# A change to a kernel

A Trainium2 kernel in Tile. Each change is traced through the code before it is run; then its result is given, and at the end why.

## The inputs

From the reference program:

~~~python
D_MODEL = 2048
BATCH = 1
SEQ = 1024
DEPTH = 1
D_MIX = D_MODEL
POOL_WIDTH = D_MIX // 2
SSM_WIDTH = D_MIX - POOL_WIDTH
POOL_WINDOWS = (2, 4, 8, 16)
N_POOL_GROUPS = len(POOL_WINDOWS)
POOL_GROUP = POOL_WIDTH // N_POOL_GROUPS
SSM_GROUP = 16
N_SSM_GROUPS = SSM_WIDTH // SSM_GROUP
SSM_STATE = 64
PLE_DIM = 256
EPS = 1e-6
DT_MIN = 1e-3
DT_MAX = 1e-1
A_RE_MAX = -1e-4
kernel_name = "hybrid_pool_s5_parallel_heads"
_drawn_inputs = setup_inputs
def setup_inputs(seed: int = 0) -> dict:
    key = jax.random.key(seed)
    ks = jax.random.split(key, 20)
    f32 = jnp.float32
    n = lambda k, shape, s: jax.random.normal(k, shape, f32) * s
    x = jax.random.normal(ks[0], (BATCH, SEQ, D_MODEL), f32)
    p = jax.random.normal(ks[1], (DEPTH, BATCH, SEQ, PLE_DIM), f32)
    norm_gain = 1.0 + n(ks[2], (DEPTH, D_MODEL), 0.02)
    w_in = n(ks[3], (DEPTH, D_MODEL, 2 * D_MIX), D_MODEL ** -0.5)
    w_pool = n(ks[4], (DEPTH, N_POOL_GROUPS, POOL_GROUP, POOL_GROUP), POOL_GROUP ** -0.5)
    pool_scale = 1.0 + n(ks[5], (DEPTH, POOL_WIDTH), 0.02)
    a_re = -0.5 + n(ks[6], (DEPTH, N_SSM_GROUPS, SSM_STATE), 0.01)
    a_im = (math.pi * jnp.arange(SSM_STATE, dtype=f32))[None, None, :] + n(
        ks[7], (DEPTH, N_SSM_GROUPS, SSM_STATE), 0.01)
    log_dt = jax.random.uniform(ks[8], (DEPTH, N_SSM_GROUPS), f32,
                                math.log(DT_MIN), math.log(DT_MAX))
    b_scale = (2.0 * SSM_GROUP) ** -0.5
    b_re = n(ks[9], (DEPTH, N_SSM_GROUPS, SSM_STATE, SSM_GROUP), b_scale)
    b_im = n(ks[10], (DEPTH, N_SSM_GROUPS, SSM_STATE, SSM_GROUP), b_scale)
    c_scale = SSM_STATE ** -0.5
    c_re = n(ks[11], (DEPTH, N_SSM_GROUPS, SSM_GROUP, SSM_STATE), c_scale)
    c_im = n(ks[12], (DEPTH, N_SSM_GROUPS, SSM_GROUP, SSM_STATE), c_scale)
    d_skip = n(ks[13], (DEPTH, SSM_WIDTH), 1.0)
    w_glu = n(ks[14], (DEPTH, SSM_WIDTH, 2 * SSM_WIDTH), SSM_WIDTH ** -0.5)
    w_out = n(ks[15], (DEPTH, D_MIX, D_MODEL), D_MIX ** -0.5)
    w_ple = n(ks[16], (DEPTH, PLE_DIM, D_MODEL), PLE_DIM ** -0.5)
    w_ple_gate = n(ks[17], (DEPTH, D_MODEL, D_MODEL), D_MODEL ** -0.5)
    final_gain = 1.0 + n(ks[18], (D_MODEL,), 0.02)
    return {"x": x, "p": p, "norm_gain": norm_gain, "w_in": w_in, "w_pool": w_pool,
            "pool_scale": pool_scale, "a_re": a_re, "a_im": a_im, "log_dt": log_dt,
            "b_re": b_re, "b_im": b_im, "c_re": c_re, "c_im": c_im, "d_skip": d_skip,
            "w_glu": w_glu, "w_out": w_out, "w_ple": w_ple, "w_ple_gate": w_ple_gate,
            "final_gain": final_gain}
def setup_inputs(seed=0):
    import zlib
    import numpy as np
    out = dict(_drawn_inputs(seed))
    spreads = {}
    factors = {'norm_gain': 5.666,
     'pool_scale': 22.026,
     'a_re': 64.0,
     'a_im': 41.92,
     'log_dt': 42.184,
     'b_re': 58.896,
     'b_im': 58.88,
     'c_re': 59.28,
     'c_im': 58.264,
     'final_gain': 8.054,
     'p': 7.946,
     'w_ple': 7.938,
     'w_ple_gate': 8.0}
    for name, (base, spread) in spreads.items():
        noise = np.random.default_rng([zlib.crc32(name.encode()), seed]).standard_normal(out[name].shape)
        drawn = base * np.exp(spread * noise) if base else spread * noise
        out[name] = __import__('jax').numpy.asarray(drawn.astype(out[name].dtype))
    for name, factor in factors.items():
        out[name] = (out[name] * factor).astype(out[name].dtype)
    return out
~~~

## The kernel

This version passes the check below. Parts that the changes do not touch are left out, as marked.

~~~python
from contextlib import ExitStack
import concourse.bass as bass
import concourse.tile as tile
from concourse import mybir
from concourse._compat import with_exitstack
from concourse.masks import make_identity
F32 = mybir.dt.float32
F32R = mybir.dt.float32r
I32 = mybir.dt.int32
AF = mybir.ActivationFunctionType
ALU = mybir.AluOpType
PSUM = bass.MemoryType.PSUM
DRAM = bass.MemoryType.DRAM
P = 128
L = 1024
HT = 512
D = 2048
KD = D // P
W = 1024
KW = W // P
G = 64
N = 64
C = 16
T = 8
NC = L // T
EPS = 1e-6
A_RE_MAX = -1e-4
MAGIC = 12582912.0
NW = 6
@with_exitstack
def hybrid_trunk(ctx: ExitStack, tc: tile.TileContext, x, p, norm_gain, w_in, w_pool, pool_scale,
                 a_re, a_im, log_dt, b_re, b_im, c_re, c_im, d_skip, w_glu, w_out, w_ple,
                 w_ple_gate, final_gain, out):
    nc = tc.nc
    sp = nc.sync
    dve = nc.vector
    act = nc.scalar
    pool = nc.gpsimd
    pe = nc.tensor
    x = x[0]
    p = p[0, 0]
    out = out[0]
    w_in = w_in[0].rearrange("(k p) c -> p k c", p=P)
    w_pool = w_pool[0]
# ... lines 45 to 48 left out
    cst = ctx.enter_context(tc.tile_pool(name="cst", bufs=1))
    s_p = ctx.enter_context(tc.tile_pool(name="s_p", bufs=32))
    q_p = ctx.enter_context(tc.tile_pool(name="q_p", bufs=2))
    r_p = ctx.enter_context(tc.tile_pool(name="r_p", bufs=3))
    w_p = ctx.enter_context(tc.tile_pool(name="w_p", bufs=NW))
    st_p = ctx.enter_context(tc.tile_pool(name="st_p", bufs=11))
    mm_p = ctx.enter_context(tc.tile_pool(name="mm_p", bufs=4, space=PSUM))
    aux_p = ctx.enter_context(tc.tile_pool(name="aux_p", bufs=4, space=PSUM))
    dr = ctx.enter_context(tc.tile_pool(name="dr", bufs=1, space=DRAM))
    ctx.enter_context(tc.manual_schedule())
    xT_d = dr.tile([D, L], F32, name="xT_d")
    u_d = dr.tile([W, T, NC], F32, name="u_d")
    g_d = dr.tile([W, T, NC], F32, name="g_d")
    sg_d = dr.tile([W, L], F32, name="sg_d")
    pg_d = dr.tile([W, L], F32, name="pg_d")
    ya_d = dr.tile([W, L], F32, name="ya_d")
    h_d = dr.tile([D, L], F32, name="h_d")
    B_d = dr.tile([P, G, P], F32, name="B_d")
    L_d = dr.tile([P, G, P], F32, name="L_d")
    K_d = dr.tile([G * C * P + P], F32, name="K_d")
    def st(dt=F32, shape=(P, HT), name="st"):
        return st_p.tile(list(shape), dt, tag="st", name=name)
    def slot(name):
        return s_p.tile([P, 2, HT], F32R, tag="S", name=name)
    def aux(name="aux"):
        return aux_p.tile([P, HT], F32, tag="aux", name=name)
    def f(ap):
        return ap.bitcast(F32)
    def tt(eng, o, a, b, op):
        eng.tensor_tensor(out=o, in0=a, in1=b, op=op)
    def ts(eng, o, a, s1, op0, s2=None, op1=None):
        if op1 is None:
            eng.tensor_scalar(out=o, in0=a, scalar1=s1, scalar2=None, op0=op0)
        else:
            eng.tensor_scalar(out=o, in0=a, scalar1=s1, scalar2=s2, op0=op0, op1=op1)
    def stt(o, a, s, b, op0, op1):
        dve.scalar_tensor_tensor(out=o, in0=a, scalar=s, in1=b, op0=op0, op1=op1)
    par = st(name="par")[0:40, 0:P]
    sp.dma_start(out=par[0:16], in_=norm_gain[0].rearrange("(k p) -> k p", p=P))
    sp.dma_start(out=par[16:32], in_=final_gain.rearrange("(k p) -> k p", p=P))
    sp.dma_start(out=par[32:40], in_=pool_scale[0].rearrange("(k p) -> k p", p=P))
    ident = cst.tile([P, P], F32, name="ident")
    make_identity(nc, ident)
    ones = cst.tile([P, P], F32, name="ones")
    dve.memset(ones, 1.0)
    inv = cst.tile([P, 16], F32, name="inv")
    for i in range(16):
        pool.memset(inv[:, i:i + 1], 1.0 / (i + 1))
    sgn = cst.tile([P, 2], F32, name="sgn")
    pool.memset(sgn[0:64, 0:1], -1.0)
    pool.memset(sgn[64:128, 0:1], 1.0)
    pool.memset(sgn[0:64, 1:2], 1.0)
    pool.memset(sgn[64:128, 1:2], -1.0)
    mhalf = cst.tile([P, 4], F32, name="mhalf")
    pool.memset(mhalf, -0.5)
    AR = cst.tile([P, 64], F32, name="AR")
    AI = cst.tile([P, 64], F32, name="AI")
    AR2 = cst.tile([P, 64], F32, name="AR2")
    AI2 = cst.tile([P, 64], F32, name="AI2")
    tA = cst.tile([P, 64], F32, name="tA")
    tB = cst.tile([P, 64], F32, name="tB")
    dT = cst.tile([16, G], F32, name="dT")
    parT = cst.tile([P, 40], F32, name="parT")
    mask = cst.tile([P, T], F32, name="mask")
    mk = st(name="mk")[0:T, 0:P]
    pool.memset(mk, 0.0)
    for i in range(T):
        pool.memset(mk.rearrange("p (c i) -> p c i", i=T)[0:T - i, :, i], 1.0)
    rstd = cst.tile([P, L], F32, tag="rs", name="rstd")
    ssq = cst.tile([P, 2, 4, 8], F32, name="ssq")
    rs4 = cst.tile([P, 2, 4], F32, name="rs4")
    chunks = []
    steps = []
    def chunk(ap, nk):
        chunks.append({"ap": ap, "nk": nk, "raw": None, "last": None})
        return len(chunks) - 1
    def step(ch, kk, mats, pre=(), post=()):
        chunks[ch]["last"] = len(steps)
        steps.append({"ch": ch, "kk": kk, "mats": mats, "pre": list(pre), "post": list(post),
                      "w": None, "nw": 1, "dur": 1.28 * len(mats)})
    def wide_step(ch, mats, post=()):
        if ch is not None:
            chunks[ch]["last"] = len(steps)
        steps.append({"ch": ch, "kk": None, "mats": mats, "pre": [], "post": list(post),
                      "w": None, "nw": 0 if ch is None else 2, "dur": 0.64 * len(mats)})
    acts = {}
    banks = {}
    bg = []
    clock = [0.0, 0.0]
    late = []
    def store(o, i, n=1):
        late.append([n, o, i])
    def emit_stores(every=False):
        for e in list(late):
            e[0] -= 1
            if e[0] < 0 or every:
                late.remove(e)
                sp.dma_start(out=e[1], in_=e[2])
    def load(c):
        ch = chunks[c]
        ch["raw"] = r_p.tile([P, 4, P], F32, tag="raw", name="raw")
        o = ch["raw"][:, 0:ch["nk"]]
        if len(ch["ap"].shape) == 2:
            o = o.rearrange("p a c -> p (a c)")
        sp.dma_start(out=o, in_=ch["ap"])
    def split(s):
        sd = steps[s]
        if sd["ch"] is None:
            return
        if sd["kk"] is None:
            raw = chunks[sd["ch"]]["raw"].rearrange("p a c -> p (a c)")
            sd["w"] = split_wide(raw)
            return
        raw = chunks[sd["ch"]]["raw"][:, sd["kk"]:sd["kk"] + 2]
        w = w_p.tile([P, 2, 2, P], F32R, tag="w", name="w")
        act.copy(out=w[:, 0], in_=raw)
        tt(dve, w[:, 1], raw, f(w[:, 0]), ALU.subtract)
        sd["w"] = w
    def split_wide(raw):
        hi, lo = (w_p.tile([P, 2, 2, P], F32R, tag="w", name="w").rearrange(
            "p a b c -> p (a b c)") for _ in range(2))
        act.copy(out=hi, in_=raw)
        tt(dve, lo, raw, f(hi), ALU.subtract)
        return hi, lo
    def run_mats(s):
        sd = steps[s]
        w = sd["w"]
        if sd["kk"] is None:
            for key, new, ak, cols, wk, start, stop in sd["mats"]:
                if start:
                    banks[key] = new()
                hi, lo = w or acts[wk]
                a = acts[ak]
                for j, (ai, b) in enumerate(((0, hi), (0, lo), (1, hi))):
                    pe.matmul(out=banks[key], lhsT=a[:, ai, cols], rhs=b, start=start and j == 0,
                              stop=stop and j == 2)
            return
        for key, ks, start, stop in sd["mats"]:
            if start:
                banks[key] = mm_p.tile([P, HT], F32, tag="mm", name="mm")
        for i in range(2):
            for j, (wi, ai) in enumerate(((0, 0), (0, 1), (1, 0))):
                for key, ks, start, stop in sd["mats"]:
                    a = acts[ks[i]]
                    pe.matmul(out=banks[key], lhsT=w[:, wi, i], rhs=a[:, ai],
                              start=start and i == 0 and j == 0, stop=stop and i == 1 and j == 2)
    SA = 4
    state = {"split": 0, "load": 0}
    def emit_loads():
        while state["load"] < len(chunks):
            c = state["load"]
            if c >= 3 and chunks[c - 3]["last"] >= state["split"]:
                return
            load(c)
            state["load"] += 1
    def emit(s):
        emit_loads()
        emit_stores()
        while (state["split"] <= min(s + SA, len(steps) - 1)
               and sum(d["nw"] for d in steps[s:state["split"] + 1]) <= NW):
            split(state["split"])
            state["split"] += 1
        sd = steps[s]
        for fn in sd["pre"]:
            fn()
        while clock[1] <= clock[0]:
            for g in list(bg):
                if next(g, "end") == "end":
                    bg.remove(g)
            clock[1] += 2.56
        run_mats(s)
        clock[0] += sd["dur"]
        for fn in sd["post"]:
            fn()
        sd["w"] = None
    def block(wap, ks, halves, akey, bkey, post):
        n = len(ks)
        for c0 in range(0, n, 4):
            nk = min(4, n - c0)
            ch = chunk(wap[:, c0:c0 + nk], nk)
            for kk in range(0, nk, 2):
                k = c0 + kk
                mats = [((bkey, h), [(akey(ks[k + i]), h) for i in range(2)], k == 0, k + 2 == n)
                        for h in halves]
                last = k + 2 == n
                step(ch, kk, mats, post=[(lambda h=h: post(h)) for h in halves] if last else ())
    xq = {}
    def x_load(h, j):
        if h and j < 6:
            xq[h, j] = s_p.tile([P, 4, 256], F32, tag="S", name="xs")
        else:
            if j % 4 == 0 or (h and j == 6):
                xq["t"] = q_p.tile([P, 4, 4, 256], F32, tag="Q", name="xq")
            xq[h, j] = xq["t"][:, j % 4]
        sp.dma_start(out=xq[h, j],
                     in_=x[h * HT:(h + 1) * HT, j * 256:(j + 1) * 256].rearrange(
                         "(t q) c -> q t c", q=P))
    def x_proc(h, j):
        xr = xq.pop((h, j))
        for d in range(2):
            k = 2 * j + d
            b = aux()
            for i in range(4):
                pe.transpose(b[:, i * P:(i + 1) * P], xr[:, i, d * P:(d + 1) * P], ident)
            xt = st(name="xt")
            act.copy(out=xt, in_=b)
            sl = slot("hn")
            acts[("hn", k), h] = sl
            ts(dve, sl[:, 0], xt, parT[:, k:k + 1], ALU.mult)
            stt(sl[:, 1], xt, parT[:, k:k + 1], f(sl[:, 0]), ALU.mult, ALU.subtract)
            store(xT_d[k * P:(k + 1) * P, h * HT:(h + 1) * HT], xt, 2)
        junk = st(name="junk")
        for i in range(4):
            act.activation(out=junk[:, 0:256], in_=xr[:, i], func=AF.Square,
                           accum_out=ssq[:, h, i, j:j + 1])
    def x_rstd_a(h):
        dve.tensor_reduce(out=rs4[:, h], in_=ssq[:, h], axis=mybir.AxisListType.X, op=ALU.add)
        ts(dve, rs4[:, h], rs4[:, h], 1.0 / D, ALU.mult, EPS, ALU.add)
        tt(pool, rs4[:, h], rs4[:, h], mhalf, ALU.pow)
    def x_rstd_d(h):
        dg = st(name="dg")
        for i in range(4):
            ts(dve, dg[:, i * P:(i + 1) * P], ident, rs4[:, h, i:i + 1], ALU.mult)
        xq["dg", h] = dg
    def x_rstd_b(h):
        b = aux()
        dg = xq.pop(("dg", h))
        for i in range(4):
            pe.matmul(out=b[:, i * P:(i + 1) * P], lhsT=ones, rhs=dg[:, i * P:(i + 1) * P],
                      start=True, stop=True)
        act.copy(out=rstd[:, h * HT:(h + 1) * HT], in_=b)
    def rs(h):
        return rstd[:, h * HT:(h + 1) * HT]
    def u_post(mb):
        def post(h):
            o = st(name="u")
            b = banks.pop((("u", mb), h))
            tt(dve, o.rearrange("p (t k) -> p k t", t=T), b.rearrange("p (k t) -> p k t", t=T),
               rs(h).rearrange("p (k t) -> p k t", t=T), ALU.mult)
            store(u_d[mb * P:(mb + 1) * P, :, h * 64:(h + 1) * 64],
                  o.rearrange("p (t k) -> p t k", t=T))
        return post
    def gate_post(nm, mb, dst):
        def post(h):
            a = st(name="ga")
            b = banks.pop(((nm, mb), h))
            tt(dve, a, b, rs(h), ALU.mult)
            s = st(name="gs")
            act.activation(out=s, in_=a, func=AF.Sigmoid)
            tt(pool if nm == "sg" else dve, s, s, a, ALU.mult)
            store(dst[mb * P:(mb + 1) * P, h * HT:(h + 1) * HT], s, 2)
        return post
    def hn_key(k):
        return ("hn", k)
    ALLK = list(range(KD))
    def in_cols(col):
        return w_in[:, :, col * P:(col + 1) * P]
    NH = 3
    for h in range(2):
        for c0 in range(0, KD, 4):
            chs = [chunk(in_cols(16 + mb)[:, c0:c0 + 4], 4) for mb in range(NH)]
            order = [(kk, mb) for kk in (0, 2) for mb in range(NH)]
            if c0 in (4, 8):
                order.sort(key=lambda a: a[1])
            for kk, mb in order:
                k = c0 + kk
                step(chs[mb], kk, [((("u", mb), h), [(("hn", k), h), (("hn", k + 1), h)],
                                    k == 0, k + 2 == KD)],
                     post=[lambda mb=mb, h=h: u_post(mb)(h)] if k + 2 == KD else ())
    for j in range(8):
        at = max(0, 3 * j - 4)
        steps[at]["pre"].append(lambda j=j: x_proc(0, j))
    for j in range(8):
        at = 3 * j + 3
        steps[at]["pre"].insert(0, lambda j=j: x_load(1, j))
        steps[at + 13]["pre"].append(lambda j=j: x_proc(1, j))
    steps[18]["pre"].append(lambda: x_rstd_a(0))
    steps[20]["pre"].append(lambda: x_rstd_d(0))
    steps[21]["pre"].append(lambda: x_rstd_b(0))
    steps[39]["pre"].append(lambda: x_rstd_a(1))
    steps[41]["pre"].append(lambda: x_rstd_d(1))
    steps[42]["pre"].append(lambda: x_rstd_b(1))
    for mb in range(NH, KW):
        block(in_cols(16 + mb), ALLK, (0, 1), hn_key, ("u", mb), u_post(mb))
    pr = {}
    def wait(n):
        for _ in range(n):
            yield
    def both(*gens):
        gens = list(gens)
        while gens:
            gens = [g for g in gens if next(g, "end") != "end"]
            yield
    def ss_prep():
        qa = q_p.tile([P, 4096], F32, tag="Q", name="qa")
        qb = q_p.tile([P, 4096], F32, tag="Q", name="qb")
        PR = qa[:, 0:576].rearrange("p (i g) -> p i g", i=9)
        PI = qa[:, 576:1152].rearrange("p (i g) -> p i g", i=9)
# ... lines 347 to 355 left out
        for j in range(2):
            sp.dma_start(out=nav[:, 0, j], in_=a_re[0])
            sp.dma_start(out=nav[:, 1, j], in_=a_im[0])
        sp.dma_start(out=na[0:64, 256:272], in_=d_skip[0].rearrange("(g c) -> g c", c=C))
        sp.dma_start(out=tmp[:, 0], in_=log_dt[0].partition_broadcast(P))
        nb = qb[0:64, 0:2048].rearrange("g (q c) -> g q c", c=C)
        for r, src in enumerate((b_re, b_im)):
            sp.dma_start(out=qb[0:64, r * 1024:(r + 1) * 1024],
                         in_=src[0].rearrange("g n c -> g (n c)"))
        yield
# ... lines 366 to 368 left out
        for r in range(2):
            pe.transpose(b[:, r * 64:(r + 1) * 64], na[0:64, r * 128:(r + 1) * 128],
                         ident[0:64, 0:64])
        pe.transpose(b[0:16, 128:192], na[0:64, 256:272], ident[0:64, 0:64])
        LR, LI, DT, MG, AN, K_, R_, E_, S_, CO, QR, QI, X1, X2 = (tmp[:, i] for i in range(1, 15))
        dve.tensor_copy(out=dT, in_=b[0:16, 128:192])
        ts(dve, LR, b[:, 0:64], A_RE_MAX, ALU.min)
        dve.tensor_copy(out=LI, in_=b[:, 64:128])
        for j in range(2):
            b = aux()
            for c in range(8):
                pe.transpose(b[:, c * 64:(c + 1) * 64], nb[:, :, 8 * j + c], ident[0:64, 0:64])
            bv = b.rearrange("p (c g) -> p g c", c=8)
            sl = slice(8 * j, 8 * j + 8)
            act.copy(out=pr["L1"][:, :, sl], in_=bv)
            dve.tensor_copy(out=pr["L2"][0:64, :, sl], in_=bv[64:128])
            dve.tensor_copy(out=pr["L2"][64:128, :, sl], in_=bv[0:64])
            yield
        def exp(o, a):
            ts(pool, R_, a, -87.0, ALU.max, 88.0, ALU.min)
            ts(pool, K_, R_, 1.4426950408889634, ALU.mult, MAGIC, ALU.add)
            ts(pool, K_, K_, MAGIC, ALU.subtract)
            for v in (-0.693359375, 2.12194440e-4):
                ts(pool, E_, K_, v, ALU.mult)
                tt(pool, R_, R_, E_, ALU.add)
            c = [1.0, 1.0, 1 / 2, 1 / 6, 1 / 24, 1 / 120, 1 / 720, 1 / 5040]
            ts(pool, E_, R_, c[7], ALU.mult)
            for i in range(6, 0, -1):
                ts(pool, E_, E_, c[i], ALU.add)
                tt(pool, E_, E_, R_, ALU.mult)
            ts(pool, K_, K_, 127.0, ALU.add, 8388608.0, ALU.mult)
            pool.tensor_copy(out=S_.bitcast(I32), in_=K_)
            ts(pool, E_, E_, 1.0, ALU.add)
            tt(pool, o, E_, S_, ALU.mult)
        tt(pool, X1, LR, LR, ALU.mult)
        tt(pool, X2, LI, LI, ALU.mult)
        tt(pool, X1, X1, X2, ALU.add)
        exp(DT, tmp[:, 0])
        yield from wait(4)
        dve.reciprocal(out=X1, in_=X1)
        tt(pool, X2, LR, DT, ALU.mult)
        exp(MG, X2)
        yield from wait(4)
        tt(pool, AN, LI, DT, ALU.mult)
        ts(pool, K_, AN, 0.15915494309189535, ALU.mult, MAGIC, ALU.add)
        ts(pool, K_, K_, MAGIC, ALU.subtract)
        for v in (-6.28125, -0.0019350051879882812, -3.019915981956753e-07):
# ... lines 416 to 461 left out
        def bc(v):
            return v.unsqueeze(2).to_broadcast([P, G, C])
# ... lines 464 to 472 left out
    def bc4(v, g0):
        return v[:, g0:g0 + 4].unsqueeze(2).to_broadcast([P, 4, T, C])
    def pw(v, g0, i0):
        return v[:, i0:i0 + T, g0:g0 + 4].rearrange("p i g -> p g i").unsqueeze(3).to_broadcast(
            [P, 4, T, C])
# ... lines 478 to 503 left out
        sp.dma_start(out=K_d[G * C * P:].unsqueeze(0), in_=z[0:1, 0:P])
# ... lines 505 to 563 left out
    V = {}
    def u_rows(dst, g0):
        sp.dma_start(out=dst.rearrange("p (g k) -> p g k", g=4),
                     in_=u_d.rearrange("(g c) t k -> (c t) g k", c=C)[:, g0:g0 + 4])
    def ss_v():
        for i in range(2):
            V[i] = q_p.tile([P, 64, 64], F32, tag="Q", name="V")
        tiles = {}
        def ld(g0):
            if g0 < G:
                bt = st(name="vb")
                ut = st(name="vu")
                sp.dma_start(out=bt.rearrange("p (g m) -> p g m", g=4), in_=B_d[:, g0:g0 + 4])
                u_rows(ut, g0)
                tiles[g0] = bt, ut
        ld(0)
        yield
        ld(4)
        yield
        for g0 in range(0, G, 4):
            ld(g0 + 8)
            bt, ut = tiles.pop(g0)
            b = aux()
            for i in range(4):
                pe.matmul(out=b[:, i * P:(i + 1) * P], lhsT=bt[:, i * P:(i + 1) * P],
                          rhs=ut[:, i * P:(i + 1) * P], start=True, stop=True)
            n = 0
            bv = b.rearrange("p (c e k) -> p c e k", c=2, e=2)
            for e in range(2):
                for r in range(2):
                    for hf in range(2):
                        o = V[hf][e * 64:e * 64 + 64, :, r * 32 + g0 // 2:r * 32 + g0 // 2 + 2]
                        i = bv[r * 64:r * 64 + 64, :, e, hf * 64:hf * 64 + 64]
                        if n % 2:
                            dve.tensor_copy(out=o.rearrange("p k c -> p c k"), in_=i)
                        else:
                            act.copy(out=o.rearrange("p k c -> p c k"), in_=i)
                        n += 1
            yield
    def cmul(eng, cur, prev, ar, ai, t1, t2):
        tt(eng, t1, prev, ar, ALU.mult)
        n = len(prev.shape)
        a, b = ("p (r c) -> p r c", 1) if n == 2 else ("p k (r c) -> p k r c", 2)
        sw = prev.rearrange(a, r=2)
        sw = sw[:, ::-1] if n == 2 else sw[:, :, ::-1]
        tt(eng, t2.rearrange(a, r=2), sw, ai.rearrange(a, r=2), ALU.mult)
        tt(eng, cur, cur, t1, ALU.add)
        tt(eng, cur, cur, t2, ALU.add)
    def bulk(eng, cur, prev):
        n = cur.shape[1]
        t1 = st(name="t1")[:, 0:n * 64].rearrange("p (k c) -> p k c", c=64)
        t2 = st(name="t2")[:, 0:n * 64].rearrange("p (k c) -> p k c", c=64)
        cmul(eng, cur, prev, AR.unsqueeze(1).to_broadcast([P, n, 64]),
             AI.unsqueeze(1).to_broadcast([P, n, 64]), t1, t2)
    def ss_scan():
        for j in range(8):
            v = V[j // 4][:, (j % 4) * 16:(j % 4) * 16 + 16]
            bulk(pool if j % 2 else dve, v[:, 1::2], v[:, 0::2])
            yield
        yield
        for k in range(3, NC, 2):
            prev = V[(k - 2) // 64][:, (k - 2) % 64]
            cur = V[k // 64][:, k % 64]
            cmul(dve, cur, prev, AR2, AI2, tA, tB)
            if k % 16 == 15:
                a = k - 15
                v = V[a // 64]
                a %= 64
                if a:
                    bulk(pool, v[:, a:a + 16:2], v[:, a - 1:a + 14:2])
                else:
                    bulk(pool, v[:, 2:16:2], v[:, 1:14:2])
                    if k > 64:
                        bulk(pool, v[:, 0:1], V[0][:, 63:64])
            if k % 4 == 3:
                yield
        yield
    def ss_y():
        tiles = {}
        def ld(g0):
            if g0 >= G:
                return
            lt, ttl, ut, sv = (st(name=nm) for nm in ("yl", "yt", "yu", "ys"))
            sp.dma_start(out=lt.rearrange("p (g m) -> p g m", g=4), in_=L_d[:, g0:g0 + 4])
            kr = K_d[g0 * C * P:]
            sp.dma_start(out=ttl.rearrange("p (g m) -> p g m", g=4),
                         in_=bass.AP(tensor=kr.tensor, offset=kr.offset,
                                     ap=[[C, P], [C * P, 4], [1, P]]))
            u_rows(ut, g0)
            tiles[g0] = lt, ttl, ut, sv
        def mask_t(g0):
            lt, tr, ut, sv = tiles[g0]
            tm = st(name="ytm")
            tt(pool, tm.rearrange("p (g c i) -> p g i c", g=4, i=T),
               tr.rearrange("p (g i c) -> p g i c", g=4, i=T),
               mask.unsqueeze(1).unsqueeze(3).to_broadcast([P, 4, T, C]), ALU.mult)
            tiles[g0] = lt, tm, ut, sv
        def shift(g0):
# ... lines 662 to 666 left out
            for e in range(2):
                dve.memset(sv[:, e, :, 0:1], 0.0)
                for r in range(2):
                    for hf in range(2):
# ... lines 671 to 674 left out
                        if n % 2:
                            dve.tensor_copy(out=o, in_=i)
                        else:
                            act.copy(out=o, in_=i)
                        n += 1
        ld(0)
        shift(0)
        yield
        mask_t(0)
        yield
        for g0 in range(0, G, 4):
            lt, ttl, ut, sv = tiles.pop(g0)
            b = aux()
            for i in range(4):
                o = b[:, i * P:(i + 1) * P]
                pe.matmul(out=o, lhsT=ttl[:, i * P:(i + 1) * P], rhs=ut[:, i * P:(i + 1) * P],
                          start=True, stop=False)
                pe.matmul(out=o, lhsT=lt[:, i * P:(i + 1) * P], rhs=sv[:, i * P:(i + 1) * P],
                          start=False, stop=True)
            del lt, ttl, ut, sv
            ld(g0 + 4)
            shift(g0 + 4)
            q = st(name="yq")
            act.activation(out=q, in_=b, func=AF.Square)
            c0 = 1.5957691216057308
            ts(dve, q, q, c0 * 0.044715, ALU.mult, c0, ALU.add)
            tt(dve, q, q, b, ALU.mult)
            act.activation(out=q, in_=q, func=AF.Sigmoid)
            tt(dve, q, q, b, ALU.mult)
            store(g_d.rearrange("(g c) t k -> (c t) g k", c=C)[:, g0:g0 + 4],
                  q.rearrange("p (g k) -> p g k", g=4))
            yield
            if g0 + 4 < G:
                mask_t(g0 + 4)
            yield
    def ssm():
        yield from ss_prep()
        yield from both(ss_b(), ss_l())
        yield
        yield from ss_v()
        yield from ss_scan()
        yield from ss_y()
    steps[40]["pre"].append(lambda: bg.append(ssm()))
    for mb in range(KW):
        block(in_cols(24 + mb), ALLK, (0, 1), hn_key, ("sg", mb), gate_post("sg", mb, sg_d))
    for mb in range(KW):
        block(in_cols(8 + mb), ALLK, (0, 1), hn_key, ("pg", mb), gate_post("pg", mb, pg_d))
    pw_t = {}
    def pool_start(gi):
        pw_t["f", gi] = q_p.tile([P, 4, L], F32, tag="Q", name="pf")
    def v_post(mb):
        def post(h):
            if ("f", mb // 2) not in pw_t:
                pool_start(mb // 2)
            b = banks.pop((("pi", mb), h))
            v = pw_t["f", mb // 2][:, mb % 2, h * HT:(h + 1) * HT]
            tt(dve, v, b, rs(h), ALU.mult)
        return post
    def pool_win(gi, m):
        ft = pw_t["f", gi]
# ... lines 735 to 739 left out
        while sh < w:
            dst = ft[:, 2 + i % 2]
            tt(pool, dst[:, sh:], src[:, sh:], src[:, :L - sh], ALU.add)
            pool.tensor_copy(out=dst[:, 0:sh], in_=src[:, 0:sh])
            src = dst
# ... lines 745 to 752 left out
        if m == 0:
            pw_t["r", gi] = q_p.tile([P, 2, 2, L], F32R, tag="Q", name="pd")
        o = pw_t["r", gi]
        for h in range(2):
            act.copy(out=o[:, m, 0, h * HT:(h + 1) * HT], in_=dst[:, h * HT:(h + 1) * HT])
            tt(dve, o[:, m, 1, h * HT:(h + 1) * HT], dst[:, h * HT:(h + 1) * HT],
               f(o[:, m, 0, h * HT:(h + 1) * HT]), ALU.subtract)
            acts[("pd", 2 * gi + m), h] = o[:, m, :, h * HT:(h + 1) * HT]
            yield
    pgt = {}
    def pg_load(mb):
        for h in range(2):
            pgt[mb, h] = st(name="pgt")
            sp.dma_start(out=pgt[mb, h], in_=pg_d[mb * P:(mb + 1) * P, h * HT:(h + 1) * HT])
    def ya_post(mb):
        def post(h):
            b = banks.pop((("pm", mb), h))
            g = pgt.pop((mb, h))
            stt(g, b, parT[:, 32 + mb:33 + mb], g, ALU.mult, ALU.mult)
            store(ya_d[mb * P:(mb + 1) * P, h * HT:(h + 1) * HT], g)
        return post
    def in_block(mb, halves=(0, 1)):
        block(in_cols(mb), ALLK, halves, hn_key, ("pi", mb), v_post(mb))
        if 1 in halves:
            steps[-1]["post"].append(lambda: bg.append(pool_win(mb // 2, mb % 2)))
    def pool_mm(gi):
        for m in range(2):
            mb = 2 * gi + m
            s0 = len(steps)
            wv = w_pool[gi].rearrange("(k q) c -> q k c", q=P)[:, :, m * P:(m + 1) * P]
            block(wv, [2 * gi, 2 * gi + 1], (0, 1), lambda k: ("pd", k), ("pm", mb), ya_post(mb))
            steps[s0 - 1]["pre"].append(lambda mb=mb: pg_load(mb))
# ... lines 785 to 794 left out
    pool_mm(0)
    i_last0 = len(steps)
    in_block(2, (1,))
    in_block(3, (1,))
    i_last1 = len(steps)
    ygt = {}
    def gT_load(ct, h):
        t = st(name="gt")
        sp.dma_start(out=t.rearrange("p (t k) -> p t k", t=T),
                     in_=g_d[ct * P:(ct + 1) * P, :, h * 64:(h + 1) * 64])
        ygt[ct, h] = t
    def gT_split(ct, h):
        t = ygt.pop((ct, h)).rearrange("p (t k) -> p t k", t=T)[:, ::-1]
        sl = slot("g")
        acts[("g", ct), h] = sl
        hi = sl[:, 0].rearrange("p (k t) -> p t k", t=T)
        lo = sl[:, 1].rearrange("p (k t) -> p t k", t=T)
        act.copy(out=hi, in_=t)
        tt(dve, lo, t, f(hi), ALU.subtract)
    def glu_post_b(j):
        def post(h):
            b = banks.pop((("gb", j), h))
            s = st(name="sb")
            act.activation(out=s, in_=b, func=AF.Sigmoid)
            tt(pool, s, s, ygt.pop(("sg", j, h)), ALU.mult)
            ygt["s", j, h] = s
        return post
    def glu_post_a(j):
        def post(h):
            a = banks.pop((("ga", j), h))
            s = ygt.pop(("s", j, h))
            tt(dve, s, a, s, ALU.mult)
            sl = slot("yb")
            acts[("yb", j), h] = sl
            act.copy(out=sl[:, 0], in_=s)
            tt(dve, sl[:, 1], s, f(sl[:, 0]), ALU.subtract)
        return post
    def sg_load(j, h):
        ygt["sg", j, h] = st(name="sgt")
        sp.dma_start(out=ygt["sg", j, h], in_=sg_d[j * P:(j + 1) * P, h * HT:(h + 1) * HT])
    GK = list(range(KW))
    def glu(j, halves):
        s0 = len(steps)
        block(w_glu[:, :, W + j * P:W + (j + 1) * P], GK, halves, lambda k: ("g", k), ("gb", j),
              glu_post_b(j))
        block(w_glu[:, :, j * P:(j + 1) * P], GK, halves, lambda k: ("g", k), ("ga", j),
              glu_post_a(j))
        for h in halves:
            steps[s0]["pre"].append(lambda h=h: sg_load(j, h))
# ... lines 844 to 854 left out
        at = i_last0 - 8 + 3 * i // 2
# ... lines 856 to 858 left out
    def ya_load(ct, h):
        yat[ct, h] = st(name="yat")
        sp.dma_start(out=yat[ct, h], in_=ya_d[ct * P:(ct + 1) * P, h * HT:(h + 1) * HT])
    def ya_split(ct, h):
        t = yat.pop((ct, h))
        if h == 0:
            if ct % 4 == 0:
                yat["q", ct // 4] = q_p.tile([P, 4, 2, HT], F32R, tag="Q", name="yaq")
            sl = yat["q", ct // 4][:, ct % 4]
        else:
            sl = slot("ya")
        acts[("ya", ct), h] = sl
        act.copy(out=sl[:, 0], in_=t)
        tt(dve, sl[:, 1], t, f(sl[:, 0]), ALU.subtract)
# ... lines 873 to 876 left out
    def xt_load(mb, h):
        xtl[mb, h] = st(name="xtl")
        sp.dma_start(out=xtl[mb, h], in_=xT_d[mb * P:(mb + 1) * P, h * HT:(h + 1) * HT])
    def h_post(mb):
        def post(h):
            b = banks.pop((("h", mb), h))
            t = xtl.pop((mb, h))
            tt(dve, t, b, t, ALU.add)
            store(h_d[mb * P:(mb + 1) * P, h * HT:(h + 1) * HT], t)
        return post
    YK = [("ya", k) for k in range(KW)] + [("yb", k) for k in range(KW)]
    def o_block(mb, halves):
        block(w_out[:, :, mb * P:(mb + 1) * P], YK, halves, lambda k: k, ("h", mb), h_post(mb))
        for h in halves:
            steps[-3]["pre"].append(lambda h=h: xt_load(mb, h))
    i_c = len(steps)
    for h in range(2):
        for mb in range(3):
# ... lines 895 to 898 left out
    for mb in range(3, KD - 3):
# ... lines 900 to 902 left out
        for mb in range(KD - 3, KD):
# ... lines 904 to 906 left out
    def h_load(k, h):
        hl[k, h] = st(name="hl")
        sp.dma_start(out=hl[k, h], in_=h_d[k * P:(k + 1) * P, h * HT:(h + 1) * HT])
    def h_split(k, h):
        t = hl.pop((k, h))
        sl = slot("h")
        acts[("h", k), h] = sl
        act.copy(out=sl[:, 0], in_=t)
        tt(dve, sl[:, 1], t, f(sl[:, 0]), ALU.subtract)
    def p_load(k, h):
        hl["p", k, h] = st(name="pl")
        sp.dma_start(out=hl["p", k, h].rearrange("q (t c) -> q t c", t=4),
                     in_=p[h * HT:(h + 1) * HT, k * P:(k + 1) * P].rearrange(
                         "(t q) c -> q t c", q=P))
    def p_proc(k, h):
        t = hl.pop(("p", k, h))
        b = aux()
        for i in range(4):
            pe.transpose(b[:, i * P:(i + 1) * P], t[:, i * P:(i + 1) * P], ident)
        sl = slot("p")
        acts[("p", k), h] = sl
        act.copy(out=sl[:, 0], in_=b)
        tt(dve, sl[:, 1], b, f(sl[:, 0]), ALU.subtract)
    fin = {}
    o4 = cst.tile([P, 2, 4], F32, name="o4")
    CG = 4
    GW = D // CG
    def fg_load():
        t = cst.tile([P, L], F32, tag="rs", name="fg")
        sp.dma_start(out=t, in_=final_gain[0:L].partition_broadcast(P))
        fin["fg"] = [t[:, 0:GW], t[:, GW:]] + [st(name="fg") for _ in range(2)]
        for i in range(2):
            sp.dma_start(out=fin["fg"][2 + i],
                         in_=final_gain[L + i * GW:L + (i + 1) * GW].partition_broadcast(P))
    def nat(h, tb):
        return fin["nat", h][tb // 2][:, tb % 2]
    def hs_pre(k, h):
        hs = st(name="hs")
        a = acts[("h", k), h]
        tt(pool, hs, f(a[:, 0]), f(a[:, 1]), ALU.add)
        fin["hs", k, h] = hs
    def back(k, h):
        if k == 0:
            fin["nat", h] = [q_p.tile([P, 2, D], F32, tag="Q", name="nat") for _ in range(2)]
        hs = fin.pop(("hs", k, h))
        if k % 4 == 0:
            fin["b"] = [aux("bk") for _ in range(4)]
        for tb in range(4):
            pe.transpose(fin["b"][tb][:, (k % 4) * P:(k % 4 + 1) * P],
                         hs[:, tb * P:(tb + 1) * P], ident)
    def back_copy(cg, h):
        for tb in range(4):
            o = nat(h, tb)[:, cg * GW:(cg + 1) * GW]
            if tb % 2:
                dve.tensor_copy(out=o, in_=fin["b"][tb])
            else:
                act.copy(out=o, in_=fin["b"][tb])
        del fin["b"]
    def sig(cg, h, tb):
        s = fin["s", tb] = st(name="sig")
        act.activation(out=s, in_=banks.pop(("dg", cg, h, tb)), func=AF.Sigmoid)
    def join(cg, h, tb):
        s = fin["s", tb]
        tt(dve, s, banks.pop(("dp", cg, h, tb)), s, ALU.mult)
        o = nat(h, tb)[:, cg * GW:(cg + 1) * GW]
        tt(dve, o, s, o, ALU.add)
    def squares(cg, h, tb):
        o = nat(h, tb)[:, cg * GW:(cg + 1) * GW]
        act.activation(out=fin.pop(("s", tb)), in_=o, func=AF.Square,
                       accum_out=ssq[:, h, tb, cg:cg + 1])
        if not (h and cg == CG - 1):
            tt(pool, o, o, fin["fg"][cg], ALU.mult)
    def norm(h, tb):
        r = o4[:, h, tb:tb + 1]
        dve.tensor_reduce(out=r, in_=ssq[:, h, tb, 0:CG], axis=mybir.AxisListType.X, op=ALU.add)
        ts(dve, r, r, 1.0 / D, ALU.mult, EPS, ALU.add)
        tt(pool, r, r, mhalf[:, 0:1], ALU.pow)
        return r
    def final(h):
        for tb in range(4):
            r = norm(h, tb)
            for j in range(2):
                o = nat(h, tb)[:, j * 1024:(j + 1) * 1024]
                if j:
                    act.activation(out=o, in_=o, func=AF.Identity, scale=r)
                else:
                    ts(dve, o, o, r, ALU.mult)
            store(out[h * HT + tb * P:h * HT + (tb + 1) * P], nat(h, tb))
            yield
    def last(tb):
        h, n = 1, nat(1, tb)
        r = norm(h, tb)
# ... lines 999 to 1006 left out
    def wide(cg, h):
        return w_ple_gate[:, :, cg * GW:(cg + 1) * GW]
    def tok(tb):
        return slice(tb * P, (tb + 1) * P)
    def mm():
        return mm_p.tile([P, HT], F32, tag="mm", name="mm")
    def embed(cg, h):
        for k in range(2):
            wide_step(chunk(w_ple[:, k, cg * GW:(cg + 1) * GW], 4),
                      [(("dp", cg, h, tb), aux, (("p", k), h), tok(tb), None, k == 0, k == 1)
                       for tb in range(4)])
    for h in range(2):
        for cg in range(CG):
            s0 = len(steps)
            if h and cg == CG - 1:
                break
            for k in range(KD):
                wide_step(chunk(w_ple_gate[:, k, cg * GW:(cg + 1) * GW], 4),
                          [(("dg", cg, h, tb), mm, (("h", k), h), tok(tb), None, k == 0,
                            k == KD - 1) for tb in range(4)],
                          post=[lambda tb=tb, cg=cg, h=h: sig(cg, h, tb) for tb in range(4)]
                          if k == KD - 1 else ())
            embed(cg, h)
            steps[-1]["post"].extend([lambda tb=tb, cg=cg, h=h: join(cg, h, tb)
                                      for tb in range(4)])
            at = s0 + (9 if h and cg == 0 else 2)
            for i in range(4):
                k = 4 * cg + i
                steps[at + i]["pre"].append(lambda k=k, h=h: hs_pre(k, h))
                steps[at + i + 1]["pre"].append(lambda k=k, h=h: back(k, h))
            steps[at + 5]["pre"].append(lambda cg=cg, h=h: back_copy(cg, h))
    i_e = len(steps)
    cg = CG - 1
    for tb in range(4):
        for c0 in range(0, KD, 4):
            wide_step(None, [(("dg", cg, 1, tb), mm, (("h", c0 + i), 1), tok(tb), ("wl", c0 + i),
                              c0 + i == 0, c0 + i == KD - 1) for i in range(4)],
                      post=[lambda tb=tb: sig(cg, 1, tb), lambda tb=tb: join(cg, 1, tb), lambda tb=tb: squares(cg, 1, tb),
                            lambda tb=tb: last(tb)][:4 if tb else 1] if c0 == 12 else ())
        if tb == 0:
            embed(cg, 1)
            steps[-1]["post"].extend([lambda: join(cg, 1, 0), lambda: squares(cg, 1, 0),
                                      lambda: last(0)])
    for i in range(4):
        k = 4 * cg + i
# ... lines 1052 to 1059 left out
    def wl_load(k):
        wl[k] = st(name="wlr")
        sp.dma_start(out=wl[k], in_=w_ple_gate[:, k, cg * GW:])
    def wl_split(k):
        raw = wl.pop(k)
        if k < 14:
            sl = slot("wl")
            hi, lo = sl[:, 0], sl[:, 1]
        elif k == 14:
            hi, lo = st(F32R, name="wlh"), st(F32R, name="wll")
        else:
            acts["wl", k] = split_wide(raw)
            return
        acts["wl", k] = hi, lo
        act.copy(out=hi, in_=raw)
        tt(dve, lo, raw, f(hi), ALU.subtract)
    i_d1 = i_d + 18 * CG
    for k in range(KD):
        at = i_d1 + 2 + 3 * k if k < 14 else i_d1 + 48 + 2 * (k - 14)
        steps[at]["pre"].append(lambda k=k: wl_load(k))
        steps[min(at + 3, i_e) if k < 15 else i_e]["pre"].append(lambda k=k: wl_split(k))
    steps[i_d + 6]["pre"].append(fg_load)
    steps[i_d1 + 2]["pre"].append(lambda: bg.append(final(0)))
    for k in range(2):
        steps[i_c2 + 4 * k]["pre"].append(lambda k=k: p_load(k, 0))
        steps[i_c2 + 4 * k + 3]["pre"].append(lambda k=k: p_proc(k, 0))
    for k in range(KD):
        at = i_c2 + 8 + k if k < 6 else i_c2 + 24 + 1 + k
        steps[at]["pre"].append(lambda k=k: h_load(k, 0))
        steps[at + 3]["pre"].append(lambda k=k: h_split(k, 0))
    for k in range(2):
        steps[i_d1 - 12 + 2 * k]["pre"].append(lambda k=k: p_load(k, 1))
        steps[i_d1 - 9 + 2 * k]["pre"].append(lambda k=k: p_proc(k, 1))
    for k in range(KD):
        at = i_d + 10 + 3 * k if k < 14 else i_d1 - 13 + (k - 14) * 2
        steps[at]["pre"].append(lambda k=k: h_load(k, 1))
        steps[at + 2]["pre"].append(lambda k=k: h_split(k, 1))
    for j in range(2):
        x_load(0, j)
    b0 = aux()
    pe.transpose(b0[:, 0:40], par, ident[0:40, 0:40])
    pe.transpose(b0[:, 40:48], mk, ident[0:T, 0:T])
    dve.tensor_copy(out=parT, in_=b0[:, 0:40])
    dve.tensor_copy(out=mask, in_=b0[:, 40:48])
    emit_loads()
    for j in range(2, 8):
        x_load(0, j)
    for s in range(len(steps)):
        emit(s)
    assert not bg, "state-space work left over"
    emit_stores(True)
_INS = ["x", "p", "norm_gain", "w_in", "w_pool", "pool_scale", "a_re", "a_im", "log_dt", "b_re",
        "b_im", "c_re", "c_im", "d_skip", "w_glu", "w_out", "w_ple", "w_ple_gate", "final_gain"]
_OUTS = [((1, 1024, 2048), "float32")]
def kernel(**inputs):
    import numpy as _np
    import concourse.bacc as _bacc
    import concourse.tile as _tile
    from concourse import mybir as _mybir
    from concourse.bass_utils import run_bass_kernel_spmd as _run
    nc = _bacc.Bacc("TRN2", target_bir_lowering=False, num_devices=1)
    arrays, args = {}, []
    for name in _INS:
        a = _np.ascontiguousarray(inputs[name])
        arrays[f"in_{name}_dram"] = a
        args.append(nc.dram_tensor(f"in_{name}_dram", a.shape, _mybir.dt.from_np(a.dtype),
                                   kind="ExternalInput").ap())
    for i, (shape, dtype) in enumerate(_OUTS):
        dt = _mybir.dt.from_np(_np.dtype(dtype))
        args.append(nc.dram_tensor(f"out_{i}_dram", shape, dt, kind="ExternalOutput").ap())
    with _tile.TileContext(nc) as tc:
        hybrid_trunk(tc, *args)
    r = _run(nc, [arrays], core_ids=[0])
    got = tuple(r.results[0][f"out_{i}_dram"] for i in range(len(_OUTS)))
    return got[0]
~~~

## The check

Each version is built for the chip and then run in the instruction-level simulator with its race detector on. The run must end, and the outputs must be finite and agree with the reference within bounds. A version can fail by a data race, a semaphore race, a deadlock, NaN or inf, wrong values, a read of memory that it has not written, or a refusal by the build. The simulator fills memory that was never written with NaN and refuses most reads of bytes that still belong to an earlier tile. Tile gives a tile its slot at its first write; tiles of one tag take their slots in the order in which the code first writes them, while other ready work may be reordered; a deadlock over slots is found when the kernel is built. The race detector takes semaphore waits and drains, with what follows from them, as order. Queue order serves between TensorE's matmuls and transposes, except in the row-tile case below; on another engine it does not order a compute instruction's write after an earlier compute instruction's read, whatever the distance. It also counts as data races, when nothing orders them, two engines on one PSUM bank and 32-partition quadrant, reads included; two matmuls from different row tiles of one tiling mode into one bank and quadrant; and two Pool instructions in which different Q7 cores both read or both write the same 16 partitions, the cores being counted from each operand's start partition. A wait on an engine's compute instruction covers its earlier compute instructions. Most reads of SBUF or PSUM bytes last written under another tensor's name are refused, padding included.

## Change 1, to the kernel above

~~~diff
--- before.py
+++ after.py
@@ -26,6 +26,8 @@
 EPS = 1e-6
 A_RE_MAX = -1e-4
 MAGIC = 12582912.0
+S0 = 36
+X0, X1, X2 = 4, 6, 8
 NW = 6
 @with_exitstack
 def hybrid_trunk(ctx: ExitStack, tc: tile.TileContext, x, p, norm_gain, w_in, w_pool, pool_scale,
@@ -83,10 +85,6 @@
             eng.tensor_scalar(out=o, in0=a, scalar1=s1, scalar2=s2, op0=op0, op1=op1)
     def stt(o, a, s, b, op0, op1):
         dve.scalar_tensor_tensor(out=o, in0=a, scalar=s, in1=b, op0=op0, op1=op1)
-    par = st(name="par")[0:40, 0:P]
-    sp.dma_start(out=par[0:16], in_=norm_gain[0].rearrange("(k p) -> k p", p=P))
-    sp.dma_start(out=par[16:32], in_=final_gain.rearrange("(k p) -> k p", p=P))
-    sp.dma_start(out=par[32:40], in_=pool_scale[0].rearrange("(k p) -> k p", p=P))
     ident = cst.tile([P, P], F32, name="ident")
     make_identity(nc, ident)
     ones = cst.tile([P, P], F32, name="ones")
@@ -115,7 +113,7 @@
     for i in range(T):
         pool.memset(mk.rearrange("p (c i) -> p c i", i=T)[0:T - i, :, i], 1.0)
     rstd = cst.tile([P, L], F32, tag="rs", name="rstd")
-    ssq = cst.tile([P, 2, 4, 8], F32, name="ssq")
+    ssq = cst.tile([P, 2, 4, 9], F32, name="ssq")
     rs4 = cst.tile([P, 2, 4], F32, name="rs4")
     chunks = []
     steps = []
@@ -206,6 +204,11 @@
         emit_stores()
         while (state["split"] <= min(s + SA, len(steps) - 1)
                and sum(d["nw"] for d in steps[s:state["split"] + 1]) <= NW):
+            ch = steps[state["split"]]["ch"]
+            if ch is not None and ch >= state["load"]:
+                emit_loads()
+                if ch >= state["load"]:
+                    break
             split(state["split"])
             state["split"] += 1
         sd = steps[s]
@@ -234,22 +237,29 @@
                 step(ch, kk, mats, post=[(lambda h=h: post(h)) for h in halves] if last else ())
     xq = {}
     def x_load(h, j):
-        if h and j < 6:
-            xq[h, j] = s_p.tile([P, 4, 256], F32, tag="S", name="xs")
+        def ld(o, c, n):
+            sp.dma_start(out=o, in_=x[h * HT:(h + 1) * HT, c:c + n].rearrange(
+                "(t q) c -> q t c", q=P))
+        if h and j == 7:
+            xq[h, j] = [st(name="xl").rearrange("p (t c) -> p t c", t=4) for _ in range(2)]
+            for d in range(2):
+                ld(xq[h, j][d], j * 256 + d * P, P)
+            return
+        if h:
+            t = s_p.tile([P, 4, 256], F32, tag="S", name="xs")
         else:
-            if j % 4 == 0 or (h and j == 6):
+            if j % 4 == 0:
                 xq["t"] = q_p.tile([P, 4, 4, 256], F32, tag="Q", name="xq")
-            xq[h, j] = xq["t"][:, j % 4]
-        sp.dma_start(out=xq[h, j],
-                     in_=x[h * HT:(h + 1) * HT, j * 256:(j + 1) * 256].rearrange(
-                         "(t q) c -> q t c", q=P))
+            t = xq["t"][:, j % 4]
+        xq[h, j] = [t[:, :, 0:P], t[:, :, P:]]
+        xq["w", h, j] = t
+        ld(t, j * 256, 256)
     def x_proc(h, j):
-        xr = xq.pop((h, j))
-        for d in range(2):
+        for d, xr in enumerate(xq[h, j]):
             k = 2 * j + d
             b = aux()
             for i in range(4):
-                pe.transpose(b[:, i * P:(i + 1) * P], xr[:, i, d * P:(d + 1) * P], ident)
+                pe.transpose(b[:, i * P:(i + 1) * P], xr[:, i], ident)
             xt = st(name="xt")
             act.copy(out=xt, in_=b)
             sl = slot("hn")
@@ -257,12 +267,21 @@
             ts(dve, sl[:, 0], xt, parT[:, k:k + 1], ALU.mult)
             stt(sl[:, 1], xt, parT[:, k:k + 1], f(sl[:, 0]), ALU.mult, ALU.subtract)
             store(xT_d[k * P:(k + 1) * P, h * HT:(h + 1) * HT], xt, 2)
+    def x_sq(h, j):
         junk = st(name="junk")
+        xr = xq.pop((h, j))
+        if h and j == 7:
+            for i in range(4):
+                for d in range(2):
+                    act.activation(out=junk[:, 0:P], in_=xr[d][:, i], func=AF.Square,
+                                   accum_out=ssq[:, h, i, j + d:j + d + 1])
+            return
+        w = xq.pop(("w", h, j))
         for i in range(4):
-            act.activation(out=junk[:, 0:256], in_=xr[:, i], func=AF.Square,
+            act.activation(out=junk[:, 0:256], in_=w[:, i], func=AF.Square,
                            accum_out=ssq[:, h, i, j:j + 1])
     def x_rstd_a(h):
-        dve.tensor_reduce(out=rs4[:, h], in_=ssq[:, h], axis=mybir.AxisListType.X, op=ALU.add)
+        dve.tensor_reduce(out=rs4[:, h], in_=ssq[:, h, :, 0:8 + h], axis=mybir.AxisListType.X, op=ALU.add)
         ts(dve, rs4[:, h], rs4[:, h], 1.0 / D, ALU.mult, EPS, ALU.add)
         tt(pool, rs4[:, h], rs4[:, h], mhalf, ALU.pow)
     def x_rstd_d(h):
@@ -303,31 +322,47 @@
     ALLK = list(range(KD))
     def in_cols(col):
         return w_in[:, :, col * P:(col + 1) * P]
-    NH = 3
+    def u_raw(mb):
+        o = xq["u", mb] = st(name="u")
+        dve.tensor_copy(out=o.rearrange("p (t k) -> p k t", t=T),
+                        in_=banks.pop((("u", mb), 0)).rearrange("p (k t) -> p k t", t=T))
+    def u_scale(mb):
+        o = xq.pop(("u", mb))
+        ov = o.rearrange("p (t k) -> p t k", t=T)
+        tt(dve, ov, ov, rs(0).rearrange("p (k t) -> p t k", t=T), ALU.mult)
+        store(u_d[mb * P:(mb + 1) * P, :, 0:64], ov)
+    NH = 4
+    first = {}
     for h in range(2):
         for c0 in range(0, KD, 4):
-            chs = [chunk(in_cols(16 + mb)[:, c0:c0 + 4], 4) for mb in range(NH)]
-            order = [(kk, mb) for kk in (0, 2) for mb in range(NH)]
+            cols = [in_cols(16 + mb)[:, c0:c0 + 4] for mb in range(NH)]
             if c0 in (4, 8):
-                order.sort(key=lambda a: a[1])
-            for kk, mb in order:
+                chs = {(kk, mb): (c, kk) for mb in range(NH)
+                       for c in [chunk(cols[mb], 4)] for kk in (0, 2)}
+            else:
+                chs = {(kk, mb): (chunk(cols[mb][:, kk:kk + 2], 2), 0) for kk in (0, 2)
+                       for mb in range(NH)}
+            for kk, mb in chs:
                 k = c0 + kk
-                step(chs[mb], kk, [((("u", mb), h), [(("hn", k), h), (("hn", k + 1), h)],
-                                    k == 0, k + 2 == KD)],
-                     post=[lambda mb=mb, h=h: u_post(mb)(h)] if k + 2 == KD else ())
-    for j in range(8):
-        at = max(0, 3 * j - 4)
-        steps[at]["pre"].append(lambda j=j: x_proc(0, j))
-    for j in range(8):
-        at = 3 * j + 3
-        steps[at]["pre"].insert(0, lambda j=j: x_load(1, j))
-        steps[at + 13]["pre"].append(lambda j=j: x_proc(1, j))
-    steps[18]["pre"].append(lambda: x_rstd_a(0))
-    steps[20]["pre"].append(lambda: x_rstd_d(0))
-    steps[21]["pre"].append(lambda: x_rstd_b(0))
-    steps[39]["pre"].append(lambda: x_rstd_a(1))
-    steps[41]["pre"].append(lambda: x_rstd_d(1))
-    steps[42]["pre"].append(lambda: x_rstd_b(1))
+                first.setdefault((h, k // 2), len(steps))
+                last = k + 2 == KD
+                step(*chs[kk, mb], [((("u", mb), h), [(("hn", k), h), (("hn", k + 1), h)],
+                                     k == 0, last)],
+                     post=[lambda mb=mb, h=h: u_post(mb)(h) if h else u_raw(mb)] if last else ())
+    for (h, j), at in first.items():
+        at = max(1, at - X1)
+        if h or j:
+            steps[at]["pre"].append(lambda h=h, j=j: x_proc(h, j))
+        steps[at + 1]["pre"].append(lambda h=h, j=j: x_sq(h, j))
+        if h or j >= X0:
+            steps[max(1, at - X2)]["pre"].append(lambda h=h, j=j: x_load(h, j))
+    for h in range(2):
+        at = first[h, 7] - X1 + 3
+        steps[at]["pre"].append(lambda h=h: x_rstd_a(h))
+        steps[at + 2]["pre"].append(lambda h=h: x_rstd_d(h))
+        steps[at + 4]["pre"].append(lambda h=h: x_rstd_b(h))
+    for mb in range(NH):
+        steps[max(first[1, 0], first[0, 7] - X1 + 8) + mb]["pre"].append(lambda mb=mb: u_scale(mb))
     for mb in range(NH, KW):
         block(in_cols(16 + mb), ALLK, (0, 1), hn_key, ("u", mb), u_post(mb))
     pr = {}
@@ -714,7 +749,7 @@
         yield from ss_v()
         yield from ss_scan()
         yield from ss_y()
-    steps[40]["pre"].append(lambda: bg.append(ssm()))
+    steps[S0]["pre"].append(lambda: bg.append(ssm()))
     for mb in range(KW):
         block(in_cols(24 + mb), ALLK, (0, 1), hn_key, ("sg", mb), gate_post("sg", mb, sg_d))
     for mb in range(KW):
@@ -1094,16 +1129,20 @@
         at = i_d + 10 + 3 * k if k < 14 else i_d1 - 13 + (k - 14) * 2
         steps[at]["pre"].append(lambda k=k: h_load(k, 1))
         steps[at + 2]["pre"].append(lambda k=k: h_split(k, 1))
-    for j in range(2):
+    x_load(0, 0)
+    par = st(name="par")[0:40, 0:P]
+    sp.dma_start(out=par[0:16], in_=norm_gain[0].rearrange("(k p) -> k p", p=P))
+    sp.dma_start(out=par[16:32], in_=final_gain.rearrange("(k p) -> k p", p=P))
+    sp.dma_start(out=par[32:40], in_=pool_scale[0].rearrange("(k p) -> k p", p=P))
+    emit_loads()
+    for j in range(1, X0):
         x_load(0, j)
     b0 = aux()
     pe.transpose(b0[:, 0:40], par, ident[0:40, 0:40])
     pe.transpose(b0[:, 40:48], mk, ident[0:T, 0:T])
     dve.tensor_copy(out=parT, in_=b0[:, 0:40])
     dve.tensor_copy(out=mask, in_=b0[:, 40:48])
-    emit_loads()
-    for j in range(2, 8):
-        x_load(0, j)
+    x_proc(0, 0)
     for s in range(len(steps)):
         emit(s)
     assert not bg, "state-space work left over"
~~~

### Trace

1. The diff, in order.
- Constants `S0 = 36` and `X0, X1, X2 = 4, 6, 8`.
- The `par` loads move from the top to the tail (tag "st").
- `ssq` grows to `[P, 2, 4, 9]`.
- `emit` gains a load check before `split`.
- `x_load` is rewritten: half 1, j = 7 goes to two "st" tiles; half 1, j < 7 to tag "S"; half 0 to tag "Q".
- `x_proc` loses the squares, which become `x_sq`. `x_rstd_a` reads 8 + h columns.
- `u_raw` and `u_scale` are new, and `NH = 4`. Chunks of two k-tiles are used for c0 = 0 and 12. All x work in the step lists is placed from `first`.
- The state-space generator starts at `steps[S0]`.
- The tail loads `x_load(0, 0)`, then `par`, then chunks, then j = 1..3, and calls `x_proc(0, 0)`.

2. Names. `ss_prep` assigns its own `X1, X2` in `LR, LI, ... X1, X2 = (...)`. That makes them local to `ss_prep`. The new scheduling code in the body of `hybrid_trunk` reads the module values 6 and 8. No clash.

3. Step numbers by hand. Half 0:
- c0 = 0 gives steps 0-7 in the order kk 0 (mb 0-3), kk 2 (mb 0-3), so `first[0,0]=0` and `first[0,1]=4`.
- c0 = 4 is mb-major over steps 8-15, so j = 2 at 8 and j = 3 at 9.
- c0 = 8 gives j = 4 at 16 and j = 5 at 17.
- c0 = 12 gives j = 6 at 24 and j = 7 at 28.

Half 1 is the same plus 32: 32, 36, 40, 41, 48, 49, 56, 60. The last k pair of half 1 runs at steps 60, 61, 62, 63 for mb 0, 1, 2, 3.

4. Is each `hn` operand made before its matmul? x_proc runs at `max(1, first - 6)`:
- Half 0: j = 1 at 1, j = 2 at 2, j = 3 at 3, j = 4 at 10, j = 7 at 22.
- Half 1: j = 0 at 26, j = 7 at 54.

The j = 0 case is `x_proc(0, 0)` at the tail, before `emit(0)`, with `parT` copied two lines above. All precede their use.

5. Is each x tile loaded before its processing? Loads come at `max(1, at - 8)`: (0,4) at 2, (0,5) at 3, (0,6) at 10, (0,7) at 14, (1,0) at 18, (1,7) at 46. Each is earlier than its x_proc. j = 4 makes the new `xq["t"]`, and 5, 6, 7 reuse it. `x_sq` comes one step after x_proc and pops both `(h, j)` and `("w", h, j)`. The `(1,7)` branch returns before the "w" pop, matching `x_load`, which makes no "w" there. This closes.

6. Slots of tag "Q" (2). The first xq tile is last read at `x_sq(0,3)`, step 4. The second is last read at `x_sq(0,7)`, step 23. `qa` and `qb` come from step 36, so both are free.

7. Slots of tag "S" (32). The worst points:
- Step 43: 26 `hn` tiles plus 2 new is 28, with xs (1,5) and (1,6) live, and xs (1,4) last read by `x_sq(1,4)`, emitted first in that step. At most 31.
- Step 50: 28 + 2 + one xs = 31.
- Step 54: 30 + 2 = 32, with xs (1,6) ended at step 51.

It fits.

8. Chunks and weights. Could the new `break` leave a step with no weights? A break needs a chunk c whose predecessor c - 3 still has a step at or after `state["split"]`. Chunks are used in step order, so when split reaches c's first step, chunk c - 3 has `last` below it and `emit_loads` loads c. For c = 3, `chunks[0]["last"]` = 0 < 3. No break leaves a step unsplit.

9. PSUM tag "mm" (4). Half 0 takes four banks at steps 0-3. `u_raw(mb)` pops them in the posts of 28-31, and half 1 takes them at 32-35. Half 1 frees them in the posts of 60-63, and the next `block` starts at 64. No slot cycle.

10. Squares. Half 1, j = 7 writes columns `j + d` = 7 and 8. `x_rstd_a(1)` reduces `0:9`, all written by step 55, and runs at 60 - 6 + 3 = 57. Half 0 reduces `0:8` at 25, after `x_sq(0,7)` at 23. Both are complete.

11. rstd for half 0. `x_rstd_d(0)` runs at 27 and `x_rstd_b(0)` at 29, writing `rstd[:, 0:512]`. `u_raw` does not read `rs`. `u_scale(mb)` runs at `max(32, 28 - 6 + 8) + mb` = 32..35, after 29. Half 0 is right: the copies from steps 28-31 wait unscaled, and the store follows the in-place multiply.

12. rstd for half 1. Is it written before its first reader? The writer is `steps[at + 4]["pre"].append(lambda h=h: x_rstd_b(h))`, with at = 57, so the pre list of step 61. Its line `act.copy(out=rstd[:, h * HT:(h + 1) * HT], in_=b)` is the only one that fills `rstd[:, 512:1024]`. The readers are the posts on the last k pair: `u_post(mb)(h) if h else u_raw(mb)`. For mb = 0, h = 1 this is the post of step 60. `emit(60)` calls `run_mats(60)` and then its posts before `emit(61)` runs any pre. So `tt(dve, o..., b..., rs(h)..., ALU.mult)` with h = 1 is traced before the copy that should supply rs(1).

13. Could something repair that order? `manual_schedule` is entered. Even where other work may be reordered, dependencies follow the order of tracing: the read at step 60 precedes the write at 61, so the dependency recorded is write-after-read, holding the copy behind the read. `rstd` got its slot from the half-0 write at 29. Its second half has no earlier writer in this kernel, since `fg`, the other tile of tag "rs", comes much later. The before code had `x_rstd_b(1)` at step 42 and its first half-1 post at step 45, so it did not have this inversion. Here mb = 1, 2, 3 (posts of 61-63) come after the write; only mb = 0 fails.

14. Remaining places. Tag "st" (11): four `u` tiles are live from 28-31 to about 37, with two to four `xt`, which fits until step 36. From there the lines of `ss_prep`, `ss_b` and `ss_l` are partly left out, so the total with the two `xl` tiles held over 46-55 cannot be formed. `par` and `mk` are still two tiles, read by the transposes into `b0`. The in-place `u_scale` has identical input and output views, and nothing else touches those bytes.

15. Weighing. The certain fault on every schedule is step 12: VectorE reads 512 columns of `rstd` that nobody has written, one step ahead of the copy. The simulator's fill there is NaN. The cause, and the first thing met, is the read of unwritten memory. A slot shortage in tag "st" is only possible and rests on unseen lines. The forecast is a read of never-written memory at `u_post(0)` for half 1.

Verdict before the run: it reads memory that it has not written, or goes out of bounds (chance of passing: 4 in 100).

### Result

The version read memory that it had not written, or went out of bounds.

~~~text
RuntimeError: Attempt to read data for sbuf tensor rstd_143 (id: 21) accessed memory that's uninitialized
~~~

## Trying a fix

Step 12 found this fault. The tensor `rstd_143` (id: 21) of the message is its `rstd`, whose half-1 columns `u_post(0)` reads at step 60 while `x_rstd_b(1)` stands at step 61. The repair moves that call to the pre list of step 60.

~~~diff
--- before.py
+++ after.py
@@ -361,5 +361,5 @@
         steps[at]["pre"].append(lambda h=h: x_rstd_a(h))
         steps[at + 2]["pre"].append(lambda h=h: x_rstd_d(h))
-        steps[at + 4]["pre"].append(lambda h=h: x_rstd_b(h))
+        steps[at + 4 - h]["pre"].append(lambda h=h: x_rstd_b(h))
     for mb in range(NH):
         steps[max(first[1, 0], first[0, 7] - X1 + 8) + mb]["pre"].append(lambda mb=mb: u_scale(mb))
~~~

For h = 1 the diagonal is made at step 59, the copy into `rstd` comes in the pre list of step 60, and its first reader in that step's post. Half 0 stays at 29, before `u_scale` at 32. One `aux` bank is taken a step earlier and `dg` is released earlier, so slots should hold. The build already passed; the remaining risk is a later fault that the stopped run hid, which weighs little. Chance of passing: 88 in 100.

The patched version passed the check.

The run confirms that moving `x_rstd_b(1)` to step 60 removes the unwritten read and that no other fault shows; the patched version was not run on a chip. The patch cures the fault, since the multiply now gets its factor. It gives up one of the two steps between the half-1 diagonal and the matmuls that read it, and nothing else of the change. Half 0 keeps its steps, and the printed lines show no other place to mend.

## Why change 1 failed

The deciding rule comes from the code's order in `emit` and from the check's refusal of unwritten reads: a read's data dependency can only be on a write that was traced before it, and the posts of a step are traced before any pre of the next. Before the change, the copy at step 42 preceded the first half-1 post at step 45.

On a chip the same program order would multiply 128 rows of u by leftover SBUF bytes, so the output would be harmed.

The trace in hindsight. Step 12 decided it, and step 13's comparison with the version before the change also recounts. Step 14 left the "st" slots open because of left-out lines of `ss_prep`, `ss_b` and `ss_l`; the failing version got past the build, and the patched version keeps those tiles and passes, so no slot cycle arises. Step 5 is too wide where it places `x_sq` one step after `x_proc`: for half 0, j = 0, `x_proc(0, 0)` is traced before `emit(0)` and `x_sq(0, 0)` in the pre list of step 2, which does not change the outcome.

To carry over. When steps are regrouped and a producer is placed by an offset from a computed step, work out the step number of the producer and of its first consumer for each half, and remember that the posts of one step run before the pre list of the next.
